# Two cross-attention mixture-of-experts blocks, then two latent-attention and recurrent layers

A Trainium2 kernel in raw Bass, and a series of changes to it. Each change is traced through the code, then its result is given.

The kernel runs two blocks, each ending in a 16-expert feed-forward, and then two further layers, with separate instruction streams for the sync, gpsimd, tensor, scalar and vector engines. Weights stream through a four-slot `ring` guarded by `ring_full` and `ring_free`. Matmul and transpose results pass through eight PSUM banks: the tensor engine raises `bank_full`, and the engine that empties the bank raises `bank_free`, the vector engine for banks 0 to 4 and the scalar engine for banks 5 to 7. Inside the expert loop the banks are handed over by counts of `gate_full`, `silu_done`, `up_full`, `h_ready`, `hT_full` and `hT_ready`, indexed by expert and token tile. Small one-column marker copies carry signals such as `gelu_done` and `shift_in` after the data they announce is complete.

## The inputs

The reference program's inputs, by name, type and shape:

~~~text
x: float32 [1, 256, 1024]
mem: float32 [1, 256, 1024]
w_in_a: float32 [1, 1024, 1536]
sgu_ln_g: float32 [1, 512]
sgu_ln_b: float32 [1, 512]
sgu_w: float32 [1, 4, 128, 128]
sgu_b: float32 [1, 4, 128]
w_in_b: float32 [1, 1024, 2048]
conv_w: float32 [1, 3, 512]
w_kv: float32 [2, 1024, 1024]
w_out: float32 [2, 1024, 1024]
ln1_g: float32 [2, 1024]
ln1_b: float32 [2, 1024]
router_w: float32 [1024, 16]
router_b: float32 [16]
w_gate: float32 [2, 16, 1024, 512]
w_up: float32 [2, 16, 1024, 512]
w_down: float32 [2, 16, 512, 1024]
ln2_g: float32 [2, 1024]
ln2_b: float32 [2, 1024]
norm_g_2: float32 [2, 1024]
w_in_2: float32 [2, 1024, 8232]
mla_qa_g_2: float32 [2, 256]
mla_w_uq_2: float32 [2, 256, 768]
mla_kva_g_2: float32 [2, 128]
mla_w_ukv_2: float32 [2, 128, 1024]
mla_q_g_2: float32 [2, 96]
mla_knope_g_2: float32 [2, 64]
mla_krope_g_2: float32 [2, 32]
fox_b_f_2: float32 [2, 8]
fox_q_g_2: float32 [2, 64]
fox_k_g_2: float32 [2, 64]
rwkv_mu_2: float32 [2, 1664]
rwkv_w0_2: float32 [2, 512]
rwkv_w_up_2: float32 [2, 64, 512]
rwkv_a0_2: float32 [2, 512]
rwkv_a_up_2: float32 [2, 64, 512]
rwkv_k_k_2: float32 [2, 512]
rwkv_k_a_2: float32 [2, 512]
rwkv_r_k_2: float32 [2, 8, 64]
rwkv_lnx_g_2: float32 [2, 512]
rwkv_lnx_b_2: float32 [2, 512]
rwkv_v0_2: float32 [1, 512]
rwkv_v_down_2: float32 [1, 512, 32]
rwkv_v_up_2: float32 [1, 32, 512]
w_pa_2: float32 [2, 512, 1024]
w_pb_2: float32 [2, 512, 1024]
w_pc_2: float32 [2, 512, 1024]
w_out_2: float32 [2, 1024, 1024]
~~~

## The kernel

This version passes the check below. Parts that the changes do not touch are left out, as marked.

~~~python
import concourse.bass as bass
from concourse import mybir
from contextlib import ExitStack
P = 128
T = 256
TT = T // P
D = 1024
KD = D // P
MIX = 512
KM = MIX // P
NHX = 4
XSCALE = P ** -0.5
NE, NG, GS = 16, 4, 4
F = 512
DEPTH = 2
ALPHA = (2 * DEPTH) ** 0.25
LN_EPS, RMS_EPS, GN_EPS = 1e-5, 1e-6, 64e-5
NH = 8
HC = 64
NOPE, ROPE, QK = 64, 32, 96
HALF = ROPE // 2
FOXK = 66
LAT = 416
CH = 64
DECAY = -0.606531
SLOT = 4096
RING = 4
PER_EXPERT = 3
PAIRS = NE * TT + 1
EPB = 4
NDB = 5
LOADS_FIRST = [[SLOT] * 7, [SLOT] * 8]
LOADS_SECOND = ([KD * LAT, SLOT, 1536, 1024, SLOT, SLOT, SLOT, SLOT, SLOT, SLOT, SLOT, KD * P] + [SLOT] * 12)
C_ID, C_STRICT, C_INCL, C_BLOCK, C_TRI, C_ONES, C_ALPHA, C_LEV = [P * n for n in range(8)]
LEVELS = 6
C_CAUSAL = C_LEV + LEVELS * P
C_SCAN = C_CAUSAL + 3 * P
C_SGU = C_SCAN + 4 * P
C_COS = C_SGU + P
C_SIN = C_COS + TT * HALF
C_SEL = C_SIN + TT * HALF
C_TIE = C_SEL + 4 * NH
NCONST = C_TIE + GS * GS
CP_CONV = 0
CP_LAYER = 13 + 6 * 4
NCOLP = 12 + DEPTH * CP_LAYER
W0, A0, KK, KA, RK, V0 = range(6)
R_SGUG, R_SGUB, R_SGUBIAS, R_RB = 0, MIX, 2 * MIX, 3 * MIX
NROWA = R_RB + NE
ROWS = {}
NROWS = 0
# ... lines 52 to 55 left out
def two_blocks(nc, x0, x0T, memT0, sguT, wfirst0, wfirst1, wmoe, wsecond, wff, lora, rw, consts, colp, rowa, lnrows, rows2, out):
    f32 = mybir.dt.float32
    ALU = mybir.AluOpType
    ACT = mybir.ActivationFunctionType
    AX = mybir.AxisListType.X
    MUL, ADD, SUB, MAX, MIN = ALU.mult, ALU.add, ALU.subtract, ALU.max, ALU.min
    ctx = ExitStack()
    with ctx:
        def sb(name, n):
            return ctx.enter_context(nc.sbuf_tensor(name, [P, n], f32))[:, :]
        semaphores = {}
        def sem(name):
            if name not in semaphores:
                semaphores[name] = ctx.enter_context(nc.semaphore(name))
            return semaphores[name]
        def v3(ap, a):
            return ap.rearrange("p (a b) -> p a b", a=a)
        def v4(ap, a, b):
            return ap.rearrange("p (a b c) -> p a b c", a=a, b=b)
# ... lines 75 to 80 left out
        rows = sb("rows", NROWS)
        rwt = v3(sb("rwt", KD * NE), KD)
        small = sb("small", 640)
        ARENA = 24200
        arena = sb("arena", ARENA)
        banks = [ctx.enter_context(nc.psum_tensor(f"bank{b}", [P, 512], f32)) for b in range(8)]
        class Carve:
            def __init__(self, at=0):
                self.at = at
            def __call__(self, *shape):
                n = 1
                for s in shape:
                    n *= s
                ap = arena[:, self.at:self.at + n]
                self.at += n
                assert self.at <= ARENA, self.at
# ... lines 97 to 101 left out
        def bc(ap, *shape):
            return ap.to_broadcast(list(shape))
        def mat(c):
            return cst[:, c:c + P]
        def mat4(c):
            return bc(mat(c).unsqueeze(1), P, 4, P)
        ident = mat(C_ID)
        def per_channel(ap, n):
            return bc(ap.unsqueeze(2), P, ap.shape[1], n)
        def per_column(ap, n):
            return bc(ap.unsqueeze(1), P, n, ap.shape[1])
        S_BN, S_MV, S_VAR, S_RSTD = small[:, 0:24], small[:, 24:28], small[:, 28:60], small[:, 60:92]
        S_MX, S_NM, S_SUM, S_RS = small[:, 92:108], small[:, 108:124], small[:, 124:140], small[:, 140:156]
        S_SC, S_SEL, S_COMB = small[:, 160:192], small[:, 192:224], small[:, 224:256]
        S_GSC, S_GRANK, S_RANK = small[:, 256:264], small[:, 264:272], small[:, 272:304]
        S_BIG, S_BIG2 = small[:, 304:432], small[:, 432:560]
        S_MARK = small[:, 600:604]
        c1 = Carve()
        memT = c1(KD, T)
        qT, kT = c1(4, T), c1(4, T)
        vmem = c1(TT, MIX)
        catT = c1(KD, T)
        uT = c1(4, T)
        vv = c1(TT, MIX)
        cgT, tmpT = c1(4, T), c1(4, T)
        hpad = c1(4, T + 2)
        sgw = c1(4, P)
        rowa_sb = c1(NROWA)
        xsc, xPT = c1(NHX, TT, T), c1(NHX, TT, T)
        sg, hh = c1(TT, F), c1(TT, F)
        hT = c1(TT, KM, P)
        bgT = uT
        c2 = Carve()
# ... lines 135 to 143 left out
        base2 = c2.at
        ca = Carve(base2)
        pcol = ca(2, T + 1)
        cnat = ca(TT, LAT)
        dcol = v3(arena[:, ca.at - TT * LAT:ca.at - TT * LAT + 2 * T], 2)
        cT = ca(3, T)
        PT = v3(arena[:, ca.at - 3 * T:ca.at], 2)
        qn, kn = ca(TT, NH, QK), ca(TT, NH, QK)
        vn2 = [ca(TT, NH, HC), ca(TT, NH, HC)]
        qTt, kTt = ca(NH, T), ca(NH, T)
        Pm = ca(NH, 3 * P)
        ffn = ca(3 * TT * NH)
        sq = Pm.rearrange("p a b -> p (a b)")
        sgm = v3(qTt.rearrange("p a b -> p (a b)"), TT)
        cr = Carve(base2)
        t_at = cr.at
        lw, cum, pp, pinv, pex, aa, kk, km, t1 = (cr(4, P) for _ in range(9))
        ci = Carve(t_at)
        Tm, TTm, Xm, Nl = (ci(2, 4, P) for _ in range(4))
        rk = cr(4, P)
        tw = cr(P)
        NTm, MTm, AkT, AbT = (cr(2, 4, P) for _ in range(4))
        Vn, Kn, Rn, Bn, Kp = (cr(MIX) for _ in range(5))
        Hs = cr(2, MIX)
        states = [cr(MIX) for _ in range(3)]
        pcs, pc0 = cr(8), cr(16)
        def flat2(ap):
            return ap.rearrange("p a b -> p (a b)")
        v_mid = flat2(t1)[0:32, 0:T]
        nuT = v3(arena[:, t_at + 5 * 512:t_at + 7 * 512], 4)
        vdiff = v3(arena[:, t_at:t_at + 2 * 512], 4)
        Wn, mv = flat2(Xm[:, 0, :, :]), flat2(Xm[:, 1, :, :])
        uv, yv = flat2(Nl[:, 0, :, :]), flat2(Nl[:, 1, :, :])
        QT = NTm
        GT = v4(MTm.rearrange("p a b c -> p (a b c)"), 2, NH)
        ysq = flat2(Tm[:, 0, :, :])
        def rowv(name):
            a, n = ROWS[name]
            return rows[:, a:a + n]
        def colv(l, which):
            a = 12 + l * CP_LAYER + 13 + 4 * which
            return col[:, a:a + 4]
        def hc(ap, h):
            return ap[:, h * HC:(h + 1) * HC]
        class Counts:
            def __init__(self, eng, name):
                self.eng, self.step, self.n = eng, sem(name + "_step"), 0
                self.seen, self.sent = {}, {}
                self.last = None
            def take(self, name, n=1):
                self.seen[name] = self.seen.get(name, 0) + n
                self.eng.wait_ge(sem(name), self.seen[name])
            def do(self, ins):
                self.n += 1
                ins.then_inc(self.step, 1)
                self.last = (self.step, self.n)
            def signal(self, ins, name):
                self.sent[name] = self.sent.get(name, 0) + 1
                ins.then_inc(sem(name), 1)
                self.last = (sem(name), self.sent[name])
            def sync(self):
                self.eng.wait_ge(*self.last)
            def chain(self, ins):
                self.do(ins)
                self.sync()
            def full(self, b):
                self.take(f"bank_full{b}")
            def free(self, ins, b):
                self.signal(ins, f"bank_free{b}")
        class TensorCounts(Counts):
            def __init__(self, eng):
                super().__init__(eng, "pe")
                self.uses = [0] * 8
                self.slots = 0
                self.open = False
                self.pending = 0
            def bank(self, b):
                if self.uses[b]:
                    self.eng.wait_ge(sem(f"bank_free{b}"), self.uses[b])
                self.uses[b] += 1
                return banks[b]
            def read(self, *bs):
                for b in bs:
                    if self.uses[b]:
                        self.eng.wait_ge(sem(f"bank_free{b}"), self.uses[b])
            def slot(self, width=SLOT):
                self.close()
                n = self.slots
                self.slots += 1
                self.open = True
                self.eng.wait_ge(sem(f"ring_full{n % RING}"), 16 * (n // RING + 1))
                return ring[:, (n % RING) * SLOT:(n % RING) * SLOT + width]
            def close(self):
                if self.open:
                    self.pending += 1
                    self.open = False
            def mark(self, ins, full):
                if full is not None:
                    ins.then_inc(sem(f"bank_full{full}"), 1)
                elif self.pending:
                    self.pending -= 1
                    ins.then_inc(sem("ring_free"), 1)
            def mm(self, o, lhsT, rhs, start=True, stop=True, full=None, loose=False):
                self.mark(nc.tensor.matmul(o, lhsT, rhs, start=start, stop=stop, skip_group_check=loose), full)
            def tr(self, o, i, full=None):
                self.mark(nc.tensor.transpose(o, i, ident), full)
        block = ctx.enter_context(nc.Block())
        per_body = EPB * PER_EXPERT
        @block.sync
        def _(sp):
            n = 0
            def load(src, width):
                nonlocal n
                if n >= RING:
                    sp.wait_ge(sem("ring_free"), n - RING + 1)
                s = n % RING
                sp.dma_start(ring[:, s * SLOT:s * SLOT + width], src).then_inc(sem(f"ring_full{s}"), 16)
                n += 1
            sp.dma_start(x_nat, x0).then_inc(sem("x_loaded"), 16)
            for i in range(DEPTH):
                at = 0
                for width in LOADS_FIRST[i]:
                    load((wfirst0, wfirst1)[i][:, at:at + width], width)
                    at += width
                with sp.Fori(0, NE // EPB) as j:
                    for s in range(per_body):
                        sp.wait_ge(sem("ring_free"), j * per_body + (n + s - RING + 1))
                        r = (n + s) % RING
                        sp.dma_start(ring[:, r * SLOT:(r + 1) * SLOT],
                                     wmoe[i, j, s, :, :]).then_inc(sem(f"ring_full{r}"), 16)
                n += NE * PER_EXPERT
            for l in range(DEPTH):
                at = 0
                for width in LOADS_SECOND:
                    load(wsecond[l, :, at:at + width], width)
                    at += width
            sp.wait_ge(sem("x_ready"), 2 * DEPTH + DEPTH)
            sp.dma_start(out, x_nat).then_inc(sem("out_stored"), 16)
            sp.wait_ge(sem("out_stored"), 16)
        @block.gpsimd
        def _(pool):
            pool.dma_start(cst, consts).then_inc(sem("cst_loaded"), 16)
            pool.dma_start(xT, x0T).then_inc(sem("xT_loaded"), 16)
            pool.dma_start(memT, memT0).then_inc(sem("memT_loaded"), 16)
            pool.dma_start(col, colp).then_inc(sem("par_loaded"), 16)
            pool.dma_start(sgw, sguT).then_inc(sem("par_loaded"), 16)
            pool.dma_start(rowa_sb, rowa[0, :].partition_broadcast(P)).then_inc(sem("par_loaded"), 16)
            pool.dma_start(rwt, rw).then_inc(sem("par_loaded"), 16)
            for n in range(2 * DEPTH):
                if n:
                    pool.wait_ge(sem("x_ready"), n)
                pool.dma_start(rows[:, 0:2 * D], lnrows[n, :].partition_broadcast(P)).then_inc(sem("rows_loaded"), 16)
            for l in range(DEPTH):
                pool.wait_ge(sem("x_ready"), 2 * DEPTH + l)
                pool.dma_start(rows, rows2[l, :].partition_broadcast(P)).then_inc(sem("rows_loaded"), 16)
                pool.dma_start(lora_sb, lora[l, :, :]).then_inc(sem("lora_loaded"), 16)
                pool.dma_start(wff_sb, wff[l, :, :, :]).then_inc(sem("lora_loaded"), 16)
        @block.tensor
        def _(pe_eng):
            pe = TensorCounts(pe_eng)
            mm, tr = pe.mm, pe.tr
            def transpose_tokens(src):
                for g, b in enumerate((0, 5, 1, 6)):
                    tt, half = g // 2, g % 2
                    bank = pe.bank(b)
                    for k in range(4):
                        tr(bank[:, k * P:(k + 1) * P], src[:, tt, (4 * half + k) * P:(4 * half + k + 1) * P],
                           full=b if k == 3 else None)
                pe.read(0, 5, 1, 6)
            def proj_T(w, rhsT, bs, tiles=4):
                for m in range(tiles):
                    b = bs[m // 2]
                    if m % 2 == 0:
                        bank = pe.bank(b)
                    for k in range(KD):
                        end = k == KD - 1 and (m % 2 == 1 or m == tiles - 1)
                        mm(bank[:, (m % 2) * T:(m % 2 + 1) * T], w[:, k, m * P:(m + 1) * P], rhsT[:, k, :],
                           start=k == 0, stop=k == KD - 1, full=b if end else None)
            def proj(w, lT, bs, n=512, kt=KD, at=0):
                for tt in range(TT):
                    bank = pe.bank(bs[tt])
                    for k in range(kt):
                        mm(bank[:, 0:n], lT[:, k, tt * P:(tt + 1) * P], w[:, k, at:at + n], start=k == 0, stop=k == kt - 1,
                           full=bs[tt] if k == kt - 1 else None)
            def wslot():
                return v3(pe.slot(), KD)
            pe_eng.wait_ge(sem("cst_loaded"), 16)
            pe_eng.wait_ge(sem("memT_loaded"), 16)
            pe_eng.wait_ge(sem("xT_loaded"), 16)
            for i in range(DEPTH):
                if i:
# ... lines 335 to 338 left out
                if i == 0:
# ... lines 340 to 344 left out
                    for c in range(TT):
                        bank = pe.bank(c)
                        for h in range(4):
                            mm(bank[:, h * P:(h + 1) * P], vv[:, c, h * P:(h + 1) * P], sgw[:, h, :],
                               full=c if h == 3 else None)
                else:
# ... lines 351 to 381 left out
                if i == 0:
                    pe_eng.wait_ge(sem("par_loaded"), 64)
                bank = pe.bank(5)
                for tt in range(TT):
                    for k in range(KD):
                        mm(bank[:, tt * NE:(tt + 1) * NE], xT[:, k, tt * P:(tt + 1) * P], rwt[:, k, :],
                           start=k == 0, stop=k == KD - 1, full=5 if tt and k == KD - 1 else None)
                pe.read(*range(8))
                for b in range(4):
                    mm(pe.bank(b)[:, :], mat(C_ALPHA), x_nat[:, b // 2, (b % 2) * 512:(b % 2 + 1) * 512], stop=False, loose=True)
                base = pe.slots
                with pe_eng.Fori(0, NE // EPB) as j:
                    def expert_slot(s, kt):
                        n = base + s
                        pe_eng.wait_ge(sem(f"ring_full{n % RING}"), j * (16 * per_body // RING) + 16 * (n // RING + 1))
                        return v3(ring[:, (n % RING) * SLOT:(n % RING + 1) * SLOT], kt)
                    for e in range(EPB):
                        pair = j * (EPB * TT) + (PAIRS * i + 1 + TT * e)
                        def gate(tt):
                            pe_eng.wait_ge(sem("silu_done"), pair + tt)
                            for k in range(KD):
                                ins = nc.tensor.matmul(banks[5][:, :], xT[:, k, tt * P:(tt + 1) * P], wg[:, k, :],
                                                       start=k == 0, stop=k == KD - 1)
                            ins.then_inc(sem("gate_full"), 1)
                        def up(tt):
                            pe_eng.wait_ge(sem("h_ready"), pair + tt)
                            for k in range(KD):
                                ins = nc.tensor.matmul(banks[4][:, :], xT[:, k, tt * P:(tt + 1) * P], wu[:, k, :],
                                                       start=k == 0, stop=k == KD - 1)
                            ins.then_inc(sem("up_full"), 1)
                        def turn(tt):
                            pe_eng.wait_ge(sem("h_ready"), pair + (tt + 1))
                            for k in range(KM):
                                ins = nc.tensor.transpose(banks[6 + tt][:, k * P:(k + 1) * P], hh[:, tt, k * P:(k + 1) * P], ident)
                                if k == 0 and tt == 0:
                                    ins.then_inc(sem("ring_free"), 1)
                            ins.then_inc(sem("hT_full"), 1)
                        def down(tt, n):
                            if n == 0:
                                pe_eng.wait_ge(sem("hT_ready"), pair + (tt - i))
                            for k in range(KM):
                                ins = nc.tensor.matmul(banks[2 * tt + n][:, :], hT[:, tt, k, :], wd[:, k, n * 512:(n + 1) * 512],
                                                       start=False, stop=True, skip_group_check=True)
                                if tt == 0 and n == 0 and k == 0:
                                    ins.then_inc(sem("ring_free"), 1)
                            if tt == 1 and n == 1:
                                ins.then_inc(sem("ring_free"), 1)
                        wg = expert_slot(3 * e, KD)
                        gate(0)
                        wu = expert_slot(3 * e + 1, KD)
                        up(0)
                        gate(1)
# ... lines 434 to 440 left out
                        down(1, 1)
                pe.slots += NE * PER_EXPERT
            def turn_qk(kdim):
                pe.take("qk_ready")
# ... lines 445 to 451 left out
            def scores(kdim):
                for h in range(NH):
                    b = h % NDB
                    bank = pe.bank(b)
                    mm(bank[:, 0:P], qTt[0:kdim, h, 0:P], kTt[0:kdim, h, 0:P])
                    mm(bank[:, P:3 * P], qTt[0:kdim, h, P:T], kTt[0:kdim, h, :], full=b)
# ... lines 458 to 472 left out
            def merge_values():
                w = v3(pe.slot(), KM)
                pe.read(0, 1, 2, 3)
                for n in range(2):
                    proj(w, oT, (n, 2 + n), kt=KM, at=n * 512)
            def merge_gates():
                for n in range(2):
                    proj(wslot(), xT, (5, 6))
            for l in range(DEPTH):
                pe.take("h_ready2")
                transpose_tokens(y_nat)
                pe_eng.wait_ge(sem("lora_loaded"), 32 * (l + 1))
                proj(v3(pe.slot(KD * LAT), KD), xT, (0, 1), n=LAT)
                bank = pe.bank(4)
# ... lines 487 to 661 left out
        def _(act_eng):
            act = Counts(act_eng, "act")
            def copy_out(o, b, bank_ap, func=ACT.Copy):
                act.full(b)
                act.free(nc.scalar.activation(o, bank_ap, func), b)
            def roots(n):
                act.take("var_ready")
                act.signal(nc.scalar.activation(S_VAR[:, 0:n], S_VAR[:, 0:n], ACT.Sqrt), "std_ready")
            def turned_x():
                for g, b in ((1, 5), (3, 6)):
                    copy_out(xT[:, 4:8, (g // 2) * P:(g // 2 + 1) * P], b, v3(banks[b][:, :], 4))
            def two_tiles(dst, b, m, func=ACT.Copy):
                copy_out(dst[:, 2 * m:2 * m + 2, :], b, v3(banks[b][:, :], 2), func)
            for i in range(DEPTH):
                if i:
                    turned_x()
                two_tiles(kT, 5, 1)
                copy_out(vmem[:, 1, :], 6, banks[6][:, :])
                if i == 0:
                    two_tiles(uT, 5, 0, ACT.Gelu)
                    two_tiles(uT, 6, 1, ACT.Gelu)
                    copy_out(vv[:, 0, :], 7, banks[7][:, :], ACT.Gelu)
                    act.full(5)
                    act.free(nc.scalar.activation(vv[:, 1, :], banks[5][:, :], ACT.Gelu), 5)
                    act.sync()
                    act.signal(nc.scalar.activation(S_MARK[:, 0:1], vv[:, 1, 0:1], ACT.Copy), "gelu_done")
                    roots(2)
                else:
                    two_tiles(bgT, 5, 0)
                    two_tiles(bgT, 6, 1)
                    two_tiles(cgT, 7, 0)
                    two_tiles(cgT, 5, 1)
                    act.sync()
                    act.signal(nc.scalar.activation(S_MARK[:, 0:1], cgT[:, 3, 0:1], ACT.Copy), "gelu_done")
                for h in range(NHX):
                    act.take("max_ready")
                    for tt in range(TT):
                        ins = nc.scalar.activation(xsc[:, h, tt, :], xsc[:, h, tt, :], ACT.Exp, bias=S_NM[:, h * TT + tt:h * TT + tt + 1],
                                                   scale=XSCALE, accum_out=S_SUM[:, h * TT + tt:h * TT + tt + 1])
                    act.signal(ins, "exp_done")
                for h in range(NHX):
                    b = 5 + h % 3
                    copy_out(xPT[:, h, :, :], b, v3(banks[b][:, :], 2))
                roots(2)
                turned_x()
                act.full(5)
                act.free(nc.scalar.activation(S_SC, banks[5][:, 0:TT * NE], ACT.Sigmoid), 5)
                act.sync()
                act.signal(nc.scalar.activation(S_MARK[:, 1:2], S_SC[:, 0:1], ACT.Copy), "scores_ready")
                nc.scalar.activation(S_MARK[:, 2:3], S_SC[:, 0:1], ACT.Silu).then_inc(sem("silu_done"), 1)
                with act_eng.Fori(0, NE // EPB) as j:
                    for e in range(EPB):
                        pair = j * (EPB * TT) + (NE * TT * i + TT * e)
                        for tt in range(TT):
                            act_eng.wait_ge(sem("gate_full"), pair + (tt + 1))
                            nc.scalar.activation(sg[:, tt, :], banks[5][:, :], ACT.Silu).then_inc(sem("silu_done"), 1)
                        for tt in range(TT):
                            act_eng.wait_ge(sem("hT_full"), pair + (tt + 1))
                            nc.scalar.activation(hT[:, tt, :, :], v3(banks[6 + tt][:, :], KM), ACT.Copy).then_inc(sem("hT_ready"), 1)
                roots(2)
            def shifted_in(n):
                for m in range(2):
                    act_shift(5 + m, 2)
            def act_shift(b, tiles):
                if act.sent.get("+shift", 0):
                    act.take("shift_done")
                act.sent["+shift"] = 1
                act.full(b)
                act.free(nc.scalar.activation(pcol[:, 0:tiles, 1:T + 1], v3(banks[b][:, 0:tiles * T], tiles), ACT.Copy), b)
                act.sync()
                act.signal(nc.scalar.activation(S_MARK[:, 0:1], pcol[:, tiles - 1, T:T + 1], ACT.Copy), "shift_in")
            def silu_gate(g):
                for m in range(2):
                    two_tiles(gates[:, g, :, :], 5 + m, m, ACT.Silu)
            def turned_qk(kdim):
                for dst, g, b in ((qTt, 2, 5), (qTt, 3, 6), (kTt, 2, 7), (kTt, 3, 5)):
                    hg = g % 2
                    copy_out(dst[0:kdim, 4 * hg:4 * hg + 4, P:T], b, v3(banks[b][0:kdim, :], 4))
            def softmax():
                for half in range(2):
                    act.take("max_ready")
                    for h in range(4):
                        for tt in range(TT):
                            at = half * 8 + tt * 4 + h
                            span = Pm[:, half * 4 + h, 0:P] if tt == 0 else Pm[:, half * 4 + h, P:3 * P]
                            ins = nc.scalar.activation(span, span, ACT.Exp, bias=S_NM[:, at:at + 1], accum_out=S_SUM[:, at:at + 1])
                    act.signal(ins, "exp_done")
            def turned_p():
                for h in range(NH):
                    b = 5 + h % 2
                    copy_out(PT[:, h % 2, :], b, banks[b][:, 0:3 * P])
            def merge_sigmoid():
                for n in range(2):
                    for tt in range(TT):
                        copy_out(sgm[:, tt, n * 512:(n + 1) * 512], 5 + tt, banks[5 + tt][:, :], ACT.Sigmoid)
                act.sync()
                act.signal(nc.scalar.activation(S_MARK[:, 0:1], sgm[:, 1, D - 1:D], ACT.Copy), "sgm_ready")
            for l in range(DEPTH):
                roots(2)
                turned_x()
                silu_gate(0)
                roots(6)
                act.take("gates_neg")
                lfe = ffn[:, TT * NH:2 * TT * NH]
                act.do(nc.scalar.activation(lfe, lfe, ACT.Exp))
                act.sync()
                act.signal(nc.scalar.activation(lfe, lfe, ACT.Ln, bias=1.0), "gates_ln")
                for n in range(2):
                    for tt in range(TT):
                        b = 5 + (2 * n + tt) % 3
                        act.full(b)
                        kv = v3(banks[b][:, :], 4)
                        act.do(nc.scalar.activation(kn[:, tt, 4 * n:4 * n + 4, 0:NOPE], kv[:, :, 0:NOPE], ACT.Copy))
                        act.free(nc.scalar.activation(vn2[0][:, tt, 4 * n:4 * n + 4, :], kv[:, :, NOPE:P], ACT.Copy), b)
                act.sync()
                act.signal(nc.scalar.activation(S_MARK[:, 0:1], vn2[0][:, 1, 7, 0:1], ACT.Copy), "kv_ready")
                roots(32)
                shifted_in(0)
                shifted_in(1)
                turned_qk(QK)
                softmax()
                for tt in range(TT):
                    copy_out(vn2[1][:, tt, :, :], 5 + tt, v3(banks[5 + tt][:, :], NH))
                silu_gate(1)
                roots(32)
                turned_p()
                shifted_in(2)
                act_shift(7, 1)
# ... lines 790 to 808 left out
                    act.do(nc.scalar.activation(flat2(pp), flat2(cum), ACT.Exp))
                    act.do(nc.scalar.activation(flat2(pinv), flat2(cum), ACT.Exp, scale=-1.0))
                    act.signal(nc.scalar.activation(flat2(pex), flat2(pex), ACT.Exp), "decay_ready")
                    for b, dst in ((5, Vn), (6, Kn), (7, Rn), (5, Bn)):
                        copy_out(dst, b, banks[b][:, :])
                    for lev in range(1, LEVELS):
                        for par in range(2):
                            copy_out(Xm[:, par, :, :], 5 + par, v3(banks[5 + par][:, :], 4))
                    for par in range(2):
                        copy_out(QT[0:64, par, :, :], 5 + par, v3(banks[5 + par][0:64, :], 4))
                    roots(8)
                merge_sigmoid()
                turned_x()
        @block.vector
        def _(dve_eng):
            dve = Counts(dve_eng, "dve")
            v = nc.vector
            chain, do, sync = dve.chain, dve.do, dve.sync
            def copy_out(o, b, bank_ap):
                dve.full(b)
                dve.free(v.tensor_copy(o, bank_ap), b)
            def turned_x():
                for g, b in ((0, 0), (2, 1)):
                    copy_out(xT[:, 0:4, (g // 2) * P:(g // 2 + 1) * P], b, v3(banks[b][:, :], 4))
            def roots(n):
                dve.take("std_ready")
                chain(v.reciprocal(S_RSTD[:, 0:n], S_VAR[:, 0:n]))
# ... lines 836 to 846 left out
            def layer_norm(src, dst, g, b, end):
                mean_var(src)
                for tt in range(TT):
                    do(v.tensor_scalar(dst[:, tt, :], src[:, tt, :], S_MV[:, 2 * tt:2 * tt + 1], S_RSTD[:, tt:tt + 1], SUB, MUL))
                n = dst.shape[2]
                sync()
                chain(v.tensor_tensor(dst, dst, per_column(g, TT), MUL))
                dve.signal(v.tensor_tensor(dst, dst, per_column(b, TT), ADD), end)
            def two_tiles(dst, b, m):
                copy_out(dst[:, 2 * m:2 * m + 2, :], b, v3(banks[b][:, :], 2))
            dve_eng.wait_ge(sem("cst_loaded"), 16)
            dve_eng.wait_ge(sem("par_loaded"), 64)
            chain(v.tensor_tensor(sgw, sgw, mat4(C_SGU), MUL))
            dve.signal(v.tensor_copy(S_BIG[:, 0:1], sgw[:, 0, 0:1]), "sgu_w_ready")
            for i in range(DEPTH):
                if i:
                    turned_x()
                two_tiles(kT, 0, 0)
                copy_out(vmem[:, 0, :], 1, banks[1][:, :])
                if i == 0:
                    for m in range(2):
                        two_tiles(qT, 2 + m, m)
                    dve.take("gelu_done")
                    layer_norm(vv, vv, rowa_sb[:, R_SGUG:R_SGUG + MIX], rowa_sb[:, R_SGUB:R_SGUB + MIX], "sgu_v_ready")
                    for c in range(TT):
                        dve.full(c)
# ... lines 873 to 876 left out
                else:
                    chain(v.memset(hpad[:, :, 0:2], 0.0))
                    dve.take("gelu_done")
                    for m in range(2):
                        dve.full(m)
                        dve.free(v.tensor_tensor(hpad[:, 2 * m:2 * m + 2, 2:], cgT[:, 2 * m:2 * m + 2, :], v3(banks[m][:, :], 2), MUL), m)
                    for m in range(2):
                        two_tiles(qT, 2 + m, m)
# ... lines 885 to 900 left out
                for h in range(NHX):
                    dve.take("exp_done")
                    chain(v.reciprocal(S_RS[:, 2 * h:2 * h + 2], S_SUM[:, 2 * h:2 * h + 2]))
                    dve.signal(v.tensor_tensor(xsc[:, h, :, :], xsc[:, h, :, :], per_channel(S_RS[:, 2 * h:2 * h + 2], T), MUL), "p_ready")
                for h in range(NHX):
                    copy_out(catT[:, 4 + h, :], 4, banks[4][:, 0:T])
                if i == 0:
                    dve_eng.wait_ge(sem("x_loaded"), 16)
                for n in range(2):
                    for tt in range(TT):
# ... lines 911 to 914 left out
                sync()
                dve_eng.wait_ge(sem("rows_loaded"), 16 * (2 * i + 1))
                layer_norm(y_nat, x_nat, rows[:, 0:D], rows[:, D:2 * D], "x_ready")
                turned_x()
                dve.take("scores_ready")
                sel4 = v3(S_SEL, TT * NG)
                chain(v.tensor_tensor(v3(S_SEL, TT), v3(S_SC, TT), per_column(rowa_sb[:, R_RB:R_RB + NE], TT), ADD))
                pairs = v3(S_BIG[:, 0:48], TT * NG)
                do(v.tensor_tensor(pairs[:, :, 0:3], sel4[:, :, 1:4], bc(sel4[:, :, 0:1], P, TT * NG, 3), ADD))
# ... lines 924 to 926 left out
                def ranks(vals, a, dst):
                    other = bc(vals.unsqueeze(2), P, a, GS, GS)
                    own = bc(vals.unsqueeze(3), P, a, GS, GS)
                    n = a * GS * GS
                    gt, eq = S_BIG[:, 0:n], S_BIG2[:, 0:n]
                    do(v.tensor_tensor(v4(gt, a, GS), other, own, ALU.is_gt))
                    chain(v.tensor_tensor(v4(eq, a, GS), other, own, ALU.is_equal))
                    chain(v.tensor_tensor(v3(eq, a), v3(eq, a), per_column(cst[:, C_TIE:C_TIE + GS * GS], a), MUL))
                    chain(v.tensor_tensor(gt, gt, eq, ADD))
                    chain(v.tensor_reduce(dst, v3(gt, a * GS), AX, ADD))
                ranks(v3(S_GSC, TT), TT, S_GRANK)
                ranks(sel4, TT * NG, S_RANK)
                do(v.tensor_scalar(S_GRANK, S_GRANK, 0.5, None, ALU.is_lt))
                chain(v.tensor_scalar(S_RANK, S_RANK, 1.5, None, ALU.is_lt))
                chain(v.tensor_tensor(v3(S_RANK, TT * NG), v3(S_RANK, TT * NG), per_channel(S_GRANK, GS), MUL))
                chain(v.tensor_tensor(S_COMB, S_SC, S_RANK, MUL))
                chain(v.tensor_reduce(S_RS[:, 0:TT], v3(S_COMB, TT), AX, ADD))
                chain(v.reciprocal(S_RS[:, 0:TT], S_RS[:, 0:TT]))
                v.tensor_tensor(v3(S_COMB, TT), v3(S_COMB, TT), per_channel(S_RS[:, 0:TT], NE), MUL).then_inc(sem("h_ready"), 1)
                dve_eng.wait_ge(sem("h_ready"), PAIRS * i + 1)
                with dve_eng.Fori(0, NE // EPB) as j:
                    for e in range(EPB):
                        for tt in range(TT):
                            pair = j * (EPB * TT) + (NE * TT * i + TT * e + tt + 1)
                            dve_eng.wait_ge(sem("up_full"), pair)
                            dve_eng.wait_ge(sem("silu_done"), pair + (i + 1))
                            v.scalar_tensor_tensor(hh[:, tt, :], banks[4][:, :], S_COMB[:, bass.ds(j * EPB + (tt * NE + e), 1)], sg[:, tt, :],
                                                   MUL, MUL).then_inc(sem("h_ready"), 1)
                dve_eng.wait_ge(sem("ring_free"), sum(len(LOADS_FIRST[k]) for k in range(i + 1)) + NE * PER_EXPERT * (i + 1))
                for b in range(4):
                    dve.free(v.tensor_copy(y_nat[:, b // 2, (b % 2) * 512:(b % 2 + 1) * 512], banks[b][:, :]), b)
                sync()
                dve_eng.wait_ge(sem("rows_loaded"), 16 * (2 * i + 2))
                layer_norm(y_nat, x_nat, rows[:, 0:D], rows[:, D:2 * D], "x_ready")
            sync()
            def squares(src, a, n, dst):
                s = v3(sq[:, 0:a * n], a)
                chain(v.tensor_tensor(s, src, src, MUL))
                do(v.tensor_reduce(dst, s, AX, ADD))
            def mean_eps(at, n, width, eps, last):
                ins = v.tensor_scalar(S_VAR[:, at:at + n], S_VAR[:, at:at + n], 1.0 / width, eps, MUL, ADD)
                dve.signal(ins, "var_ready") if last else do(ins)
            def scaled(view, r, gain, a, n):
                chain(v.tensor_tensor(view, view, per_channel(r, n), MUL))
                chain(v.tensor_tensor(view, view, per_column(gain, a), MUL))
            def rope(src, dst, nh):
# ... lines 973 to 985 left out
            def flat3(ap):
                return ap.rearrange("p a b c -> p (a b) c")
            def shift(l, first, tiles):
                dve.take("shift_in")
                chain(v.tensor_tensor(dcol[:, 0:tiles, :], pcol[:, 0:tiles, 0:T], pcol[:, 0:tiles, 1:T + 1], SUB))
                for m in range(tiles):
                    mu = 12 + l * CP_LAYER + first + m
                    ins = v.scalar_tensor_tensor(sh[:, first + m, :], dcol[:, m, :], col[:, mu:mu + 1], pcol[:, m, 1:T + 1], MUL, ADD)
                    if m == tiles - 1:
                        dve.signal(ins, "shift_done")
                    else:
                        do(ins)
            def turned_qk(kdim):
                for dst, g, b in ((qTt, 0, 0), (qTt, 1, 1), (kTt, 0, 2), (kTt, 1, 3)):
                    copy_out(dst[0:kdim, 4 * g:4 * g + 4, 0:P], b, v3(banks[b][0:kdim, :], 4))
# ... lines 1001 to 1011 left out
            def normalise():
                for half in range(2):
                    hs, at = slice(4 * half, 4 * half + 4), 8 * half
                    dve.take("exp_done")
                    chain(v.reciprocal(S_RS[:, at:at + 8], S_SUM[:, at:at + 8]))
                    do(v.tensor_tensor(Pm[:, hs, 0:P], Pm[:, hs, 0:P], per_channel(S_RS[:, at:at + 4], P), MUL))
                    dve.signal(v.tensor_tensor(Pm[:, hs, P:3 * P], Pm[:, hs, P:3 * P], per_channel(S_RS[:, at + 4:at + 8], T), MUL), "p_ready")
            def gated_out(g):
                for j in range(4):
                    dve.full(j)
                    dve.free(v.tensor_tensor(oT[:, j, :], banks[j][:, 0:T], gates[:, g, j, :], MUL), j)
            def merge(first):
                dve.take("sgm_ready")
                for n in range(2):
                    for tt in range(TT):
                        b = n + 2 * tt
                        dve.full(b)
                        half = slice(n * 512, (n + 1) * 512)
                        o = merged[:, tt, half] if first else sgm[:, tt, half]
                        dve.free(v.tensor_tensor(o, banks[b][:, :], sgm[:, tt, half], MUL), b)
                sync()
                if not first:
                    do(v.tensor_tensor(merged, merged, sgm, ADD))
            for l in range(DEPTH):
                for tt in range(TT):
# ... lines 1037 to 1040 left out
                roots(TT)
                dve_eng.wait_ge(sem("rows_loaded"), 16 * (2 * DEPTH + l + 1))
                for tt in range(TT):
                    ins = v.scalar_tensor_tensor(y_nat[:, tt, :], x_nat[:, tt, :], S_RSTD[:, tt:tt + 1], rowv("norm"), MUL, MUL)
                    dve.signal(ins, "h_ready2") if tt else do(ins)
                turned_x()
                for tt in range(TT):
                    copy_out(cnat[:, tt, :], tt, banks[tt][:, 0:LAT])
# ... lines 1049 to 1057 left out
                scaled(cnat[:, :, 0:256], S_RSTD[:, 0:2], rowv("qa"), TT, 256)
                chain(v.tensor_tensor(cnat[:, :, 256:384], cnat[:, :, 256:384], per_channel(S_RSTD[:, 2:4], 128), MUL))
                dve.signal(v.tensor_tensor(cnat[:, :, 256:384], cnat[:, :, 256:384], per_column(rowv("kva"), TT), MUL), "lat_ready")
                n = TT * NH
# ... lines 1062 to 1182 left out
                    def to_end(dst, src):
                        return v.tensor_tensor(dst.rearrange("p a (c t) -> p (a c) t", c=2), src.rearrange("p a (c t) -> p (a c) t", c=2),
                                               per_channel(pcs, CH), MUL)
# ... lines 1186 to 1295 left out
def kernel(**inputs):
# ... lines 1297 to 1300 left out
    a = {k: np.asarray(v) for k, v in inputs.items()}
    def tiles(w):
        k, n = w.shape
        return w.reshape(k // P, P, n).transpose(1, 0, 2).reshape(P, -1)
    def cut(w, edges):
        return [tiles(w[:, lo:hi]) for lo, hi in zip(edges[:-1], edges[1:])]
    def chan(w):
        return w.reshape(-1, P).T
    def cat(parts):
        return np.ascontiguousarray(np.concatenate(parts, axis=1))
# ... lines 1311 to 1324 left out
        def c(lo, n=MIX):
            return tiles(w[:, lo:lo + n])
# ... lines 1327 to 1354 left out
    aps = [nc.dram_tensor(k, v.shape, mybir.dt.float32, kind="ExternalInput").ap() for k, v in arrays.items()]
    out = nc.dram_tensor("out", (P, TT, D), mybir.dt.float32, kind="ExternalOutput").ap()
# ... lines 1357 to 1361 left out
~~~

## The check

Each version is built for the chip and then run in the instruction-level simulator with its race detector on. The run must end, and the outputs must be finite and agree with the reference within bounds. A version can fail by a data race (a PSUM bank conflict among them), a semaphore race, a deadlock, NaN or inf, wrong values, a read of memory that it has not written, or a refusal by the build. The simulator fills memory that was never written with NaN and refuses most reads of bytes that still belong to an earlier tile.

## Change 1, to the kernel above

~~~diff
--- before.py
+++ after.py
@@ -26,7 +26,6 @@
 SLOT = 4096
 RING = 4
 PER_EXPERT = 3
-PAIRS = NE * TT + 1
 EPB = 4
 NDB = 5
 LOADS_FIRST = [[SLOT] * 7, [SLOT] * 8]
@@ -115,7 +114,6 @@
         S_SC, S_SEL, S_COMB = small[:, 160:192], small[:, 192:224], small[:, 224:256]
         S_GSC, S_GRANK, S_RANK = small[:, 256:264], small[:, 264:272], small[:, 272:304]
         S_BIG, S_BIG2 = small[:, 304:432], small[:, 432:560]
-        S_MARK = small[:, 600:604]
         c1 = Carve()
         memT = c1(KD, T)
         qT, kT = c1(4, T), c1(4, T)
@@ -167,6 +165,7 @@
         Hs = cr(2, MIX)
         states = [cr(MIX) for _ in range(3)]
         pcs, pc0 = cr(8), cr(16)
+        print("arena", c1.at, ca.at, cr.at)
         def flat2(ap):
             return ap.rearrange("p a b -> p (a b)")
         v_mid = flat2(t1)[0:32, 0:T]
@@ -396,7 +395,7 @@
                         pe_eng.wait_ge(sem(f"ring_full{n % RING}"), j * (16 * per_body // RING) + 16 * (n // RING + 1))
                         return v3(ring[:, (n % RING) * SLOT:(n % RING + 1) * SLOT], kt)
                     for e in range(EPB):
-                        pair = j * (EPB * TT) + (PAIRS * i + 1 + TT * e)
+                        pair = j * (EPB * TT) + (NE * TT * i + TT * e)
                         def gate(tt):
                             pe_eng.wait_ge(sem("silu_done"), pair + tt)
                             for k in range(KD):
@@ -418,7 +417,7 @@
                             ins.then_inc(sem("hT_full"), 1)
                         def down(tt, n):
                             if n == 0:
-                                pe_eng.wait_ge(sem("hT_ready"), pair + (tt - i))
+                                pe_eng.wait_ge(sem("hT_ready"), pair + (tt + 1))
                             for k in range(KM):
                                 ins = nc.tensor.matmul(banks[2 * tt + n][:, :], hT[:, tt, k, :], wd[:, k, n * 512:(n + 1) * 512],
                                                        start=False, stop=True, skip_group_check=True)
@@ -684,7 +683,7 @@
                     act.full(5)
                     act.free(nc.scalar.activation(vv[:, 1, :], banks[5][:, :], ACT.Gelu), 5)
                     act.sync()
-                    act.signal(nc.scalar.activation(S_MARK[:, 0:1], vv[:, 1, 0:1], ACT.Copy), "gelu_done")
+                    act.signal(nc.scalar.activation(S_BIG2[:, 0:1], vv[:, 1, 0:1], ACT.Copy), "gelu_done")
                     roots(2)
                 else:
                     two_tiles(bgT, 5, 0)
@@ -692,7 +691,7 @@
                     two_tiles(cgT, 7, 0)
                     two_tiles(cgT, 5, 1)
                     act.sync()
-                    act.signal(nc.scalar.activation(S_MARK[:, 0:1], cgT[:, 3, 0:1], ACT.Copy), "gelu_done")
+                    act.signal(nc.scalar.activation(S_BIG2[:, 0:1], cgT[:, 3, 0:1], ACT.Copy), "gelu_done")
                 for h in range(NHX):
                     act.take("max_ready")
                     for tt in range(TT):
@@ -707,8 +706,7 @@
                 act.full(5)
                 act.free(nc.scalar.activation(S_SC, banks[5][:, 0:TT * NE], ACT.Sigmoid), 5)
                 act.sync()
-                act.signal(nc.scalar.activation(S_MARK[:, 1:2], S_SC[:, 0:1], ACT.Copy), "scores_ready")
-                nc.scalar.activation(S_MARK[:, 2:3], S_SC[:, 0:1], ACT.Silu).then_inc(sem("silu_done"), 1)
+                act.signal(nc.scalar.activation(S_BIG2[:, 127:128], S_SC[:, 0:1], ACT.Copy), "scores_ready")
                 with act_eng.Fori(0, NE // EPB) as j:
                     for e in range(EPB):
                         pair = j * (EPB * TT) + (NE * TT * i + TT * e)
@@ -729,7 +727,7 @@
                 act.full(b)
                 act.free(nc.scalar.activation(pcol[:, 0:tiles, 1:T + 1], v3(banks[b][:, 0:tiles * T], tiles), ACT.Copy), b)
                 act.sync()
-                act.signal(nc.scalar.activation(S_MARK[:, 0:1], pcol[:, tiles - 1, T:T + 1], ACT.Copy), "shift_in")
+                act.signal(nc.scalar.activation(S_BIG2[:, 0:1], pcol[:, tiles - 1, T:T + 1], ACT.Copy), "shift_in")
             def silu_gate(g):
                 for m in range(2):
                     two_tiles(gates[:, g, :, :], 5 + m, m, ACT.Silu)
@@ -755,7 +753,7 @@
                     for tt in range(TT):
                         copy_out(sgm[:, tt, n * 512:(n + 1) * 512], 5 + tt, banks[5 + tt][:, :], ACT.Sigmoid)
                 act.sync()
-                act.signal(nc.scalar.activation(S_MARK[:, 0:1], sgm[:, 1, D - 1:D], ACT.Copy), "sgm_ready")
+                act.signal(nc.scalar.activation(S_BIG2[:, 0:1], sgm[:, 1, D - 1:D], ACT.Copy), "sgm_ready")
             for l in range(DEPTH):
                 roots(2)
                 turned_x()
@@ -774,7 +772,7 @@
                         act.do(nc.scalar.activation(kn[:, tt, 4 * n:4 * n + 4, 0:NOPE], kv[:, :, 0:NOPE], ACT.Copy))
                         act.free(nc.scalar.activation(vn2[0][:, tt, 4 * n:4 * n + 4, :], kv[:, :, NOPE:P], ACT.Copy), b)
                 act.sync()
-                act.signal(nc.scalar.activation(S_MARK[:, 0:1], vn2[0][:, 1, 7, 0:1], ACT.Copy), "kv_ready")
+                act.signal(nc.scalar.activation(S_BIG2[:, 0:1], vn2[0][:, 1, 7, 0:1], ACT.Copy), "kv_ready")
                 roots(32)
                 shifted_in(0)
                 shifted_in(1)
@@ -942,14 +940,13 @@
                 chain(v.tensor_tensor(S_COMB, S_SC, S_RANK, MUL))
                 chain(v.tensor_reduce(S_RS[:, 0:TT], v3(S_COMB, TT), AX, ADD))
                 chain(v.reciprocal(S_RS[:, 0:TT], S_RS[:, 0:TT]))
-                v.tensor_tensor(v3(S_COMB, TT), v3(S_COMB, TT), per_channel(S_RS[:, 0:TT], NE), MUL).then_inc(sem("h_ready"), 1)
-                dve_eng.wait_ge(sem("h_ready"), PAIRS * i + 1)
+                chain(v.tensor_tensor(v3(S_COMB, TT), v3(S_COMB, TT), per_channel(S_RS[:, 0:TT], NE), MUL))
                 with dve_eng.Fori(0, NE // EPB) as j:
                     for e in range(EPB):
                         for tt in range(TT):
                             pair = j * (EPB * TT) + (NE * TT * i + TT * e + tt + 1)
                             dve_eng.wait_ge(sem("up_full"), pair)
-                            dve_eng.wait_ge(sem("silu_done"), pair + (i + 1))
+                            dve_eng.wait_ge(sem("silu_done"), pair)
                             v.scalar_tensor_tensor(hh[:, tt, :], banks[4][:, :], S_COMB[:, bass.ds(j * EPB + (tt * NE + e), 1)], sg[:, tt, :],
                                                    MUL, MUL).then_inc(sem("h_ready"), 1)
                 dve_eng.wait_ge(sem("ring_free"), sum(len(LOADS_FIRST[k]) for k in range(i + 1)) + NE * PER_EXPERT * (i + 1))
~~~

The change drops `S_MARK`, sends its marker writes to columns of `S_BIG2`, removes the extra Silu activation and the extra `h_ready` increment, and renumbers the expert-loop waits to match; it also prints arena sizes. Two things are to be checked: whether every scalar-engine write to `S_BIG2` is ordered against its uses in `ranks`, and whether each `silu_done`, `h_ready` and `hT_ready` threshold matches the increments issued.

`ranks` is the printed vector-engine user of `S_BIG2`: `eq` reaches column 127, and every operation on it is a `chain`. The `gelu_done` marker writes column 0 and `scores_ready` column 127; `dve.take` passes both before `ranks` in the same block. Conversely, `h_ready` rises with a `scalar_tensor_tensor` issued after `ranks`, `turn` waits for it before raising `hT_full`, and the scalar engine's expert loop waits for `hT_full`. Block 1's markers and those of the second loop therefore follow the `ranks` before them.

Each block now raises `silu_done`, `h_ready` and `hT_ready` 32 times, and `pair` is 32i + 8j + 2e. `turn` and `down` ask for `pair + (tt + 1)`, the same tile's increment, and the vector loop asks `silu_done` for its own tile number. In block 0 the first `gate(0)` and `up(0)` ask for 0, but `pe.read(*range(8))` has already waited for banks 4 and 5 to be freed, the latter by the Sigmoid. `S_COMB` is complete before the loop because its last product is now a `chain`.

Verdict: it passes the check.

Result: the version passed the check.

## Change 2, to the kernel above

~~~diff
--- before.py
+++ after.py
@@ -729,7 +729,7 @@
                 act.full(b)
                 act.free(nc.scalar.activation(pcol[:, 0:tiles, 1:T + 1], v3(banks[b][:, 0:tiles * T], tiles), ACT.Copy), b)
                 act.sync()
-                act.signal(nc.scalar.activation(S_MARK[:, 0:1], pcol[:, tiles - 1, T:T + 1], ACT.Copy), "shift_in")
+                act.signal(nc.scalar.activation(S_BIG2[:, 0:1], pcol[:, tiles - 1, T:T + 1], ACT.Copy), "shift_in")
             def silu_gate(g):
                 for m in range(2):
                     two_tiles(gates[:, g, :, :], 5 + m, m, ACT.Silu)
~~~

The change makes the one-column copy in `act_shift` that signals `shift_in` write to `S_BIG2[:, 0:1]` instead of `S_MARK[:, 0:1]`. Two things are to be checked: whether that write is ordered against every vector-engine access to the first column of `S_BIG2`, and whether `shift_in` still rises only after the copy into `pcol` has completed.

`ranks` is the printed vector-engine code that touches `S_BIG2`, through `eq`, and it runs only in the first loop. Each `eq` operation is a `chain`, so the vector engine waits for its completion before it reaches the expert loop. There `scalar_tensor_tensor` raises `h_ready`, `turn` waits for `h_ready` and raises `hT_full`, and the scalar engine waits for `hT_full` before each copy into `hT`. `act_shift` is called only after both scalar-engine expert loops, so its marker follows block 1's `ranks`. No printed vector-engine line touches that column later, so the write is ordered.

In `act_shift` the copy into `pcol` carries the `bank_free` increment of bank `b`, recorded in `self.last`. The printed frees of banks 5 to 7 are all the scalar engine's, so `act.sync()` waits for exactly this copy's completion. Only then is the marker issued; it reads `pcol[:, tiles - 1, T:T + 1]` and raises `shift_in`. The destination column has no part in that order, and `shift` on the vector engine still takes one `shift_in` per call.

Verdict: it passes the check.

Result: the version passed the check.

## Change 3, to the kernel above

~~~diff
--- before.py
+++ after.py
@@ -418,7 +418,7 @@
                             ins.then_inc(sem("hT_full"), 1)
                         def down(tt, n):
                             if n == 0:
-                                pe_eng.wait_ge(sem("hT_ready"), pair + (tt - i))
+                                pe_eng.wait_ge(sem("hT_ready"), pair + (tt + 1))
                             for k in range(KM):
                                 ins = nc.tensor.matmul(banks[2 * tt + n][:, :], hT[:, tt, k, :], wd[:, k, n * 512:(n + 1) * 512],
                                                        start=False, stop=True, skip_group_check=True)
@@ -684,7 +684,7 @@
                     act.full(5)
                     act.free(nc.scalar.activation(vv[:, 1, :], banks[5][:, :], ACT.Gelu), 5)
                     act.sync()
-                    act.signal(nc.scalar.activation(S_MARK[:, 0:1], vv[:, 1, 0:1], ACT.Copy), "gelu_done")
+                    act.signal(nc.scalar.activation(S_BIG2[:, 0:1], vv[:, 1, 0:1], ACT.Copy), "gelu_done")
                     roots(2)
                 else:
                     two_tiles(bgT, 5, 0)
~~~

The change raises the `hT_ready` threshold in `down` from `pair + (tt - i)` to `pair + (tt + 1)` and moves the first block's `gelu_done` marker write from `S_MARK` to `S_BIG2`. Two things are to be checked: whether the scalar engine's `hT_ready` increments reach every threshold in `down` under the existing `pair`, and whether the marker write is ordered against vector-engine uses of `S_BIG2`.

`PAIRS` is 33, so at block 0, expert 0, `pair` is 1: it counts the extra Silu and the extra `h_ready`. `hT_ready` has no extra increment; the scalar loop raises it once per copy into `hT`, twice per expert. With `pair + (tt + 1)`, `down(0, 0)` asks for 2, the second tile's copy, although it uses only the first. If `turn(1)` follows `down(0, 0)` in the lines left out, the second copy waits for `hT_full` at 2 and the tensor engine stops at `down(0, 0)`. If not, it stops at `down(1, 0)`, which asks for 3 where expert 0 supplies 2.

A third increment needs the scalar engine to reach expert 1: two Silu steps behind `gate_full`, then a copy behind `hT_full` at 3. The tensor engine issues expert 1's `gate(0)` and `turn(0)` only after expert 0's closing `down(1, 1)`. So the tensor engine waits for `hT_ready`, the scalar engine waits for tensor work of the same loop, and neither moves, whatever the order of the calls inside the expert.

The marker write is harmless: it raises `gelu_done`, and block 0's vector engine passes `dve.take("gelu_done")` before `ranks` first writes `S_BIG2`.

Verdict: it deadlocks.

Result: the version deadlocked.

~~~text
DeadlockException: Deadlock detected!
simulate(): machine quiescent with 22 timeline(s) still parked — deadlock:
  Core 0: PE waits for ACT, ACT waits for PE.
  The program has branches, so an instruction said to be still to come may never run.
  Core 0: PE is stuck at I-789 (Matmult, kernel.py:423): hT_ready (Sem140) is 1 and must be >= 2. ACT I-5183 (Activation, kernel.py:720) adds 1 on each pass of its loop, and ACT is stuck in that loop at I-5185; 15 more instructions would add to it.
  Core 0: ACT is stuck at I-5185 (Activation, kernel.py:720): hT_full (Sem139) is 1 and must be >= 2. PE I-777 (Matmult, kernel.py:415) adds 1 on each pass of its loop, and PE is stuck in that loop at I-789; 15 more instructions would add to it.
[cut]
~~~

## Change 4, to the kernel above

~~~diff
--- before.py
+++ after.py
@@ -774,7 +774,7 @@
                         act.do(nc.scalar.activation(kn[:, tt, 4 * n:4 * n + 4, 0:NOPE], kv[:, :, 0:NOPE], ACT.Copy))
                         act.free(nc.scalar.activation(vn2[0][:, tt, 4 * n:4 * n + 4, :], kv[:, :, NOPE:P], ACT.Copy), b)
                 act.sync()
-                act.signal(nc.scalar.activation(S_MARK[:, 0:1], vn2[0][:, 1, 7, 0:1], ACT.Copy), "kv_ready")
+                act.signal(nc.scalar.activation(S_BIG2[:, 0:1], vn2[0][:, 1, 7, 0:1], ACT.Copy), "kv_ready")
                 roots(32)
                 shifted_in(0)
                 shifted_in(1)
@@ -818,7 +818,6 @@
                         copy_out(QT[0:64, par, :, :], 5 + par, v3(banks[5 + par][0:64, :], 4))
                     roots(8)
                 merge_sigmoid()
-                turned_x()
         @block.vector
         def _(dve_eng):
             dve = Counts(dve_eng, "dve")
~~~

The change moves the `kv_ready` marker write from `S_MARK` to `S_BIG2[:, 0:1]` and removes the scalar engine's `turned_x()` after `merge_sigmoid()`. Two things are to be checked: whether every use of banks 5 and 6 by `transpose_tokens` still gets the `bank_free5` and `bank_free6` increments its `pe.read` awaits, and whether the marker write is ordered against vector-engine uses of `S_BIG2`.

`transpose_tokens` takes banks 0, 5, 1 and 6 through `pe.bank`, raising `uses` by one each, and closes with `pe.read(0, 5, 1, 6)`. Printed frees of banks 5 and 6 are all the scalar engine's. At the end of a pass `merge_gates` uses each of the two banks twice, and `merge_sigmoid` frees each twice. The removed `turned_x()` freed the use after those, that of the newly transposed tokens. Now `bank_free5` stays one below `uses[5]`, and the tensor engine halts in `pe.read`.

The scalar engine goes on to the next pass and waits in `roots(2)` for `var_ready`. The vector engine raises that at the top of its next pass, which it reaches only through this layer's matmuls on the new `xT`, and those stand behind `pe.read`. Each engine waits for the next, so nothing moves; in the last pass the scalar stream has no further free at all.

The `kv_ready` marker is ordered: the scalar engine has passed the expert loops, whose `hT_full` counts follow the vector engine's `ranks`.

Verdict: it deadlocks.

Result: the version deadlocked.

~~~text
DeadlockException: Deadlock detected!
simulate(): machine quiescent with 28 timeline(s) still parked — deadlock:
  core 0 I-3375: parked on SemWait { wait: SyncWait { sync_type: semaphore, id: 119, ant_name: Some("bank_free5"), wait_mode: sem_ge_imm, wait_value: Some(60), wait_reg: None }, receive_overhead_ns: 12 }
  core 0 I-342: parked on SemWait { wait: SyncWait { sync_type: semaphore, id: 105, ant_name: Some("ring_free"), wait_mode: sem_ge_imm, wait_value: Some(133), wait_reg: None }, receive_overhead_ns: 0 }
  core 0 I-411: parked on SemWait { wait: SyncWait { sync_type: semaphore, id: 106, ant_name: Some("x_ready"), wait_mode: sem_ge_imm, wait_value: Some(5), wait_reg: None }, receive_overhead_ns: 8 }
[cut]
~~~
